# A change to a kernel

A Trainium2 kernel in raw Bass. Each change is traced through the code before it is run; then its result is given, and at the end why.

## The inputs

From the reference program:

~~~python
D_MODEL = 1024
BATCH = 1
SEQ = 512
DEPTH = 1
CHUNK = 64
POOL_GROUPS = 4
POOL_WINDOWS = (2, 4, 8, 16)
POOL_WIDTH = D_MODEL // 2
POOL_GROUP_DIM = POOL_WIDTH // POOL_GROUPS
SB_HEAD_DIM = 64
SB_HEADS = D_MODEL // 128
SB_WIDTH = SB_HEADS * SB_HEAD_DIM
SB_BLOCK = 128
MEM_LEN = 256
X_HEADS = 4
X_HEAD_DIM = D_MODEL // 16
X_WIDTH = X_HEADS * X_HEAD_DIM
N_BRANCHES = 3
D_FF = -(-8 * D_MODEL // (3 * 256)) * 256
RMS_EPS = 1e-6
IN_WIDTH = POOL_WIDTH + 3 * SB_WIDTH + X_WIDTH + N_BRANCHES * D_MODEL
DEPTH_2 = 2
N_MIXERS = 2
N_HGRN_LAYERS = (DEPTH_2 + 1) // 2
N_MLA_LAYERS = DEPTH_2 // 2
HGRN_EXPAND = 128
HGRN_HEADS = D_MODEL // HGRN_EXPAND
HGRN_VDIM = D_MODEL // HGRN_HEADS
HGRN_CHUNK = 64
MLA_HEADS = D_MODEL // 128
MLA_NOPE = 128
MLA_ROPE = 64
MLA_QK_HEAD = MLA_NOPE + MLA_ROPE
MLA_V_HEAD = 128
MLA_Q_LORA = D_MODEL // 4
MLA_KV_LORA = D_MODEL // 4
ROPE_THETA = 10000.0
Q_BLOCK = 128
D_FF_2 = 2816
FFN_CONV = 3
_drawn_inputs = setup_inputs
def setup_inputs(seed=0):
    out = dict(first_inputs(seed))
    for name, value in second_inputs(seed + 1).items():
        if name != "x":
            out[name + "_2"] = value
    return out
def setup_inputs(seed=0):
    import zlib
    import numpy as np
    out = dict(_drawn_inputs(seed))
    spreads = {}
    factors = {'pool_scale': 3.601,
     'norm_mem': 8.0,
     'norm_mix_post': 3.002,
     'norm_ffn_pre': 2.834,
     'norm_ffn_post': 4.221,
     'norm_mix_2': 5.392,
     'norm_ffn_2': 4.335,
     'hgrn_out_norm_2': 7.423,
     'mla_q_a_norm_2': 8.0,
     'mla_kv_a_norm_2': 8.0,
     'mla_q_norm_2': 8.0,
     'mla_k_norm_2': 8.0,
     'ffn_conv_b_2': 8.0}
    for name, (base, spread) in spreads.items():
        noise = np.random.default_rng([zlib.crc32(name.encode()), seed]).standard_normal(out[name].shape)
        drawn = base * np.exp(spread * noise) if base else spread * noise
        out[name] = __import__('jax').numpy.asarray(drawn.astype(out[name].dtype))
    for name, factor in factors.items():
        out[name] = (out[name] * factor).astype(out[name].dtype)
    return out
~~~

## The kernel

This version passes the check below. Parts that the changes do not touch are left out, as marked.

~~~python
from contextlib import ExitStack
import numpy as np
import concourse.bass as bass
from concourse import mybir
P = 128
S = 512
D = 1024
KD = D // P
M = 256
FF = 2816
NFF = FF // P
GROUPS = (12, NFF - 12)
# ... lines 13 to 15 left out
TILE = S
# ... lines 17 to 19 left out
SLOTS = 4
WIDE = 3
# ... lines 22 to 47 left out
class Signal:
    def __init__(self, sem):
        self.sem, self.n, self.table, self.counted = sem, 0, {}, False
    def mark(self, *event):
        self.n += 1
        assert self.table.setdefault(event, self.n) == self.n, event
        return self.sem, 1
    def at(self, *event):
        return self.sem, self.table[event] if self.counted else 0
class NoInstruction:
    def then_inc(self, sem, by):
        return self
# ... lines 60 to 68 left out
        self.unit, self.table, self.ahead = 0, None, False
    def wait_ge(self, sem, value):
        if self.real and self.met.get(id(sem), 0) < value:
            self.met[id(sem)] = value
            self.op.wait_ge(sem, value)
# ... lines 74 to 77 left out
class Memory:
    def __init__(self, nc, ctx):
# ... lines 80 to 84 left out
        self.h = sb("residual", KD * TILE)
# ... lines 86 to 92 left out
        self.rstd = sb("rstd", TILE)
        self.rstd2 = self.big[:, 19 * TILE:20 * TILE]
        self.small = sb("small", 64)
        self.g_bank = ctx.enter_context(nc.psum_tensor("ps_gemm", [P, 4 * 512], F32))
        self.a_bank = ctx.enter_context(nc.psum_tensor("ps_attend", [P, 4 * 512], F32))
        self.T = Signal(sem("s_tensor_done"))
        self.A = Signal(sem("s_scalar_done"))
        self.V = Signal(sem("s_vector_done"))
        self.U = Signal(sem("s_weights_used"))
        self.s_hi = sem("s_weights_high")
        self.s_lo = sem("s_weights_low")
        self.s_raw = [sem(f"s_weights_raw{j}") for j in range(SLOTS)]
# ... lines 105 to 110 left out
    def recount(self):
        for signal in (self.T, self.A, self.V, self.U):
# ... lines 113 to 118 left out
    def ab(self, b, w=512, off=0):
        return self.a_bank[:, b * 512 + off:b * 512 + off + w]
    def bank(self, b, w=512):
        return self.gb(b, w) if b < 4 else self.ab(b - 4, w)
    def big_tile(self, k, n=1):
        return self.big[:, k * TILE:(k + n) * TILE]
    def high_tile(self, k):
        return self.bigr[:, k * TILE:(k + 1) * TILE]
    def sq_tile(self, k, width=TILE):
        return self.sq[:, k * TILE:k * TILE + width]
def short_unit(m, u):
    return m.before <= u < m.before + N_SHORT
def high(m, s):
    if s.ahead:
        s.ahead = False
        return
    u = s.unit
    s.unit += 1
    if u >= m.n_units:
        return
    j, w = u % SLOTS, UNIT_S if short_unit(m, u) else UNIT
    s.wait_ge(m.s_raw[j], 16 * (u // SLOTS + 1))
# ... lines 141 to 146 stand in the diff
    t.wait_ge(m.s_lo, u + 1)
    return (u % SLOTS) * UNIT
def products(m, t, out, base, pairs, start=True, stop=True):
    for n, (blk, xh, xl) in enumerate(pairs):
        c = base + blk * P
        t.op.matmul(out, m.wh[:, c:c + P], xh, start=start and n == 0, stop=False, skip_group_check=True)
        t.op.matmul(out, m.wl[:, c:c + P], xh, start=False, stop=False, skip_group_check=True)
        ins = t.op.matmul(out, m.wh[:, c:c + P], xl, start=False, stop=stop and n == len(pairs) - 1,
                          skip_group_check=True)
    return ins
def pe_tile(m, t, event, out, xh, xl, quarters=range(4)):
    base = take_unit(m, t)
    w = TILE
    for q in quarters:
        pairs = [(kb, xh[:, kb * w:(kb + 1) * w], xl[:, kb * w:(kb + 1) * w]) for kb in (2 * q, 2 * q + 1)]
        ins = products(m, t, out, base, pairs, start=q == 0, stop=q == 3)
        if q == 3:
            ins.then_inc(*m.U.mark(*event))
            t.unit += 1
def pe_wide(m, t, kb, events, xh, xl):
    sl = slice(kb * TILE, (kb + 1) * TILE)
    bases = [take_unit(m, t, n) for n in range(WIDE)]
    for b, base in enumerate(bases):
        ins = products(m, t, m.gb(b), base, [(kb, xh[:, sl], xl[:, sl])], start=kb == 0, stop=kb == KD - 1)
        if kb == KD - 1:
            ins.then_inc(*m.U.mark(*events[b]))
    if kb == KD - 1:
        t.unit += WIDE
def pe_sum_over_partitions(m, t, event, out, src):
    t.op.matmul(out, m.col("ones", 0, P), src, start=True, stop=True).then_inc(*m.T.mark(*event))
def act_rstd(m, s, event, out, ps, size):
    s.op.activation(out, ps, ACT.Ln, bias=m.col("eps"), scale=1.0 / size).then_inc(*m.A.mark(*event, "ln"))
    s.wait_ge(*m.A.at(*event, "ln"))
    s.op.activation(out, out, ACT.Exp, scale=-0.5).then_inc(*m.A.mark(*event))
def act_operand(m, s, stage, j, src, hi, gain, width=TILE):
    s.op.activation(hi, src, ACT.Identity, scale=gain).then_inc(*m.A.mark(stage, "high", j))
    act_square(m, s, stage, j, src, width)
def act_square(m, s, stage, j, src, width=TILE):
# ... lines 185 to 189 left out
    s.op.activation(m.sq_tile(j % 2, width), src, ACT.Square).then_inc(*m.A.mark(stage, "square", j))
def dve_operand(m, v, stage, j, src, hi, lo, gain, width=TILE):
    v.wait_ge(*m.A.at(stage, "high", j))
    v.op.scalar_tensor_tensor(out=lo, in0=src, scalar=gain, in1=hi.bitcast(F32), op0=ALU.mult,
                              op1=ALU.subtract).then_inc(*m.V.mark(stage, "low", j))
    dve_square_sum(m, v, stage, j, width)
def dve_square_sum(m, v, stage, j, width=TILE):
# ... lines 197 to 199 left out
    if j > 1:
        v.wait_ge(*m.V.at(stage, "sum", j - 1))
    v.op.tensor_tensor(m.ss[:, 0:width], m.ss[:, 0:width], m.sq_tile(j % 2, width), ALU.add)\
        .then_inc(*m.V.mark(stage, "sum", j))
def residual_tile(m, j):
    sl = slice(j * TILE, (j + 1) * TILE)
    return m.h[:, sl], m.nh[:, sl], m.nl[:, sl]
def pe_norm_start(m, t, stage, events):
    for kb in range(KD):
        t.wait_ge(*m.V.at(stage, "low", kb))
# ... lines 210 to 222 stand in the diff
    return v.op.scalar_tensor_tensor(out=dst, in0=ps, scalar=scale, in1=m.rstd[:, 0:dst.shape[1]], op0=ALU.mult,
                                     op1=ALU.mult)
def pe_to_tokens(m, t, event, bank, src, blocks):
    for b in range(blocks):
        ins = t.op.transpose(bank[:, b * P:(b + 1) * P], src[:, b * P:(b + 1) * P], m.col("ident", 0, P))
    ins.then_inc(*m.T.mark(*event))
def memory_tiles(m, j):
    mem = m.big[:, 4 * TILE:8 * TILE]
    sl, lo = slice(j * M, (j + 1) * M), slice((KD + j) * M, (KD + j + 1) * M)
    return mem[:, sl], m.bigr[:, sl], m.bigr[:, lo]
def pe_memory(m, t):
    t.wait_ge(m.s_gains, 16)
    for j in range(4):
        base = take_unit(m, t)
        for kb in range(KD):
            _, hi, lo = memory_tiles(m, kb)
            t.wait_ge(*m.V.at("mem", "low", kb))
            ins = products(m, t, m.ab(j // 2, M, (j % 2) * M), base, [(kb, hi, lo)], start=kb == 0 and j % 2 == 0,
                           stop=kb == KD - 1)
        ins.then_inc(*m.U.mark("mem", j))
        t.unit += 1
    t.wait_ge(*m.V.at("mem", "sum", KD - 1))
    pe_sum_over_partitions(m, t, ("mem", "total"), m.ab(3, M), m.ss[:, 0:M])
def act_memory(m, s):
# ... lines 247 to 249 left out
    for j in range(KD):
        src, hi, _ = memory_tiles(m, j)
        act_operand(m, s, "mem", j, src, hi, m.col("g_mem", j), M)
        if j in (1, 3, 5):
            high(m, s)
    for _ in range(4):
        high(m, s)
    s.wait_ge(*m.T.at("mem", "total"))
    act_rstd(m, s, ("mem", "rstd"), m.rstd2[:, 0:M], m.ab(3, M), D)
def dve_memory(m, v):
    v.wait_ge(m.s_gains, 16)
    v.wait_ge(m.s_mem, 16)
    for j in range(KD):
        src, hi, lo = memory_tiles(m, j)
        dve_operand(m, v, "mem", j, src, hi, lo, m.col("g_mem", j), M)
def act_input(m, s):
    s.wait_ge(m.s_x, 16)
    for j in range(KD):
        src, hi, _ = residual_tile(m, j)
# ... lines 269 to 273 left out
def dve_input(m, v):
    v.wait_ge(m.s_x, 16)
    for j in range(KD):
        src, hi, lo = residual_tile(m, j)
        dve_operand(m, v, "in", j, src, hi, lo, m.col("g_mix_pre", j))
def dve_memory_values(m, v):
    v.wait_ge(*m.A.at("mem", "rstd"))
    for j in range(4):
        v.wait_ge(*m.U.at("mem", j))
# ... lines 283 to 290 left out
def act_memory_values(m, s):
    for j in range(2):
        s.wait_ge(*m.T.at("mem", "values", j))
        s.op.activation(m.big[:, (4 + j) * M:(5 + j) * M], m.ab(2, M), ACT.Copy).then_inc(*m.A.mark("mem", "values", j))
# ... lines 295 to 299 left out
    for _ in range(g + 1):
        src, dst = dst, (b if dst is a else a)
    return p, a, b, src, dst
def pe_pool(m, t, g):
    bank = pool_bank(g)
    *_, src, _ = pool_tiles(m, g)
    t.wait_ge(*m.V.at("pool", "mixed", g))
    t.op.matmul(m.gb(bank), m.col("w_mix", g * P, P), src, start=True, stop=True).then_inc(*m.T.mark("pool", g))
def act_pool(m, s, g):
# ... lines 309 to 311 left out
    s.op.activation(dst, m.gb(pool_bank(g)), ACT.Identity, scale=m.col("pool_scale", g))\
        .then_inc(*m.A.mark("pool", "scaled", g))
    s.wait_ge(*m.A.at("pool", "scaled", g))
    s.op.activation(m.bigr[:, o:o + TILE], dst, ACT.Copy).then_inc(*m.A.mark("pool", "high", g))
def dve_pool_low(m, v, g):
# ... lines 317 to 319 left out
    v.op.tensor_tensor(m.bigr[:, o + 4 * TILE:o + 5 * TILE], dst, m.bigr[:, o:o + TILE].bitcast(F32), ALU.subtract)\
        .then_inc(*m.V.mark("pool", "low", g))
def dve_pool(m, v, g):
    p, a, b, _, _ = pool_tiles(m, g)
    v.wait_ge(*m.U.at("pool", g))
    if g:
        v.wait_ge(*m.T.at("pool", g - 1))
        v.wait_ge(*m.V.at("pool", "low", g - 1))
# ... lines 328 to 344 left out
def pe_cross(m, t):
# ... lines 346 to 349 left out
    for tb in range(TB):
# ... lines 351 to 357 left out
        if tb < TB - 1:
            bank = pool_bank(tb + 1)
            if bank < 2:
                t.wait_ge(*m.V.at("cross", "q", bank))
# ... lines 362 to 380 left out
    for u in range(2):
        base = take_unit(m, t)
        for k in range(4):
            j = 4 * u + k
            t.wait_ge(*m.V.at("cross", "low", 1))
            t.wait_ge(*(m.A.at("cross", "kept", j - 4) if u else m.A.at("pool", "scaled", (k - 2) % 4)))
            pairs = [(2 * k + kb, m.high_tile(kb), m.high_tile(2 + kb)) for kb in range(2)]
            products(m, t, m.gb(k), base, pairs).then_inc(*(m.T.mark("cross", "kept", j) if k < 3 else
                                                            m.U.mark("cross", "kept", j)))
        t.unit += 1
def act_cross(m, s):
    _, _, _, prob, pt = cross_tiles(m)
# ... lines 393 to 412 left out
        s.op.activation(m.high_tile(j), m.ab(j), ACT.Copy).then_inc(*m.A.mark("cross", "high", j))
# ... lines 414 to 421 left out
def dve_cross(m, v):
    _, _, xq, prob, _ = cross_tiles(m)
# ... lines 424 to 434 left out
        v.op.tensor_scalar(nb, mx, -0.125, None, ALU.mult).then_inc(*m.V.mark("cross", "bias", tb))
# ... lines 436 to 455 left out
def pe_stick(m, t, i):
# ... lines 457 to 464 left out
        for kb in (0, 1, 3, 2):
# ... lines 466 to 468 left out
        for kb in range(TB):
# ... lines 470 to 475 left out
        for kb in range(TB):
# ... lines 477 to 484 left out
        for kb in range(TB):
# ... lines 486 to 510 left out
    base = take_unit(m, t)
    for half in range(2):
# ... lines 513 to 522 left out
        products(m, t, m.gb(2 + half), base, pairs).then_inc(*(m.U if half else m.T).mark("stick", "pooled", i, half))
    t.unit += 1
    values(1)
def act_stick(m, s, i):
    _, _, _, vtok, lg = stick_tiles(m)
# ... lines 528 to 540 left out
    def gates(half):
# ... lines 542 to 547 left out
        s.op.activation(m.sq_tile(half), m.sq_tile(half), ACT.Sigmoid).then_inc(*m.A.mark("stick", "gate2", i, half))
# ... lines 549 to 552 left out
    for _ in range(3):
# ... lines 554 to 557 left out
    s.op.activation(vtok, m.ab(3), ACT.Copy).then_inc(*m.A.mark("stick", "vtok", i))
# ... lines 559 to 568 left out
def dve_stick(m, v, i):
    q, k, vt, _, lg = stick_tiles(m)
# ... lines 571 to 577 left out
    def gates(half):
        v.wait_ge(*m.U.at("stick", "gate0", i, half))
        dve_scaled(m, v, keep[half], m.gb(0)).then_inc(*m.V.mark("stick", "gate0", i, half))
        v.wait_ge(*m.U.at("stick", "gate2", i, half))
        dve_scaled(m, v, m.sq_tile(half), m.gb(1)).then_inc(*m.V.mark("stick", "gate2", i, half))
        v.wait_ge(*m.A.at("stick", "gate2", i, half))
        v.wait_ge(*m.A.at("cross", "kept", 7))
        v.op.tensor_tensor(y(half), y(half), m.sq_tile(half), ALU.mult).then_inc(*m.V.mark("stick", "gated", i, half))
    def pooled(half):
        v.wait_ge(*(m.U if half else m.T).at("stick", "pooled", i, half))
# ... lines 588 to 592 left out
    for n, (name, dst) in enumerate((("q", q), ("k", k), ("v", vt))):
        v.wait_ge(*m.U.at("stick", name, i))
# ... lines 595 to 605 left out
    v.op.tensor_tensor(m.bigr[:, O_LOW + i * TILE:O_LOW + (i + 1) * TILE], m.ab(3),
                       m.bigr[:, O_HIGH + i * TILE:O_HIGH + (i + 1) * TILE].bitcast(F32), ALU.subtract)\
        .then_inc(*m.V.mark("stick", "low", i))
def pe_merge(m, t):
    for j in range(0, KD, 2):
        for n in range(2):
            t.wait_ge(*(m.V.at("merge", "gate", j - 2 + n) if j else m.V.at("stick", "gate0" if n == 0 else "gate2", 3, 1)))
            pe_tile(m, t, ("merge", "gate", j + n), m.gb(n), m.nh, m.nl)
        base = take_unit(m, t)
        t.wait_ge(*m.V.at("stick", "low", 3))
        for n in range(2):
# ... lines 617 to 619 left out
            products(m, t, m.gb(2 + n), base, pairs).then_inc(*(m.U if n else m.T).mark("merge", "out", j + n))
        t.unit += 1
def act_merge(m, s):
    for j in range(0, KD, 2):
        for n in range(2):
            high(m, s)
            s.tables(SIGMOID)
            s.wait_ge(*m.V.at("merge", "gate", j + n))
            s.op.activation(m.sq_tile(n), m.sq_tile(n), ACT.Sigmoid).then_inc(*m.A.mark("merge", "gate", j + n))
        high(m, s)
        for n in range(2):
            s.wait_ge(*m.V.at("merged", "all", j + n))
            s.op.activation(m.high_tile(j + n), m.big_tile(j + n), ACT.Copy).then_inc(*m.A.mark("merge", "high", j + n))
def dve_merge(m, v):
    for j in range(0, KD, 2):
        for n in range(2):
            v.wait_ge(*m.U.at("merge", "gate", j + n))
            if j:
                v.wait_ge(*m.V.at("merged", "all", j - 2 + n))
            dve_scaled(m, v, m.sq_tile(n), m.gb(n)).then_inc(*m.V.mark("merge", "gate", j + n))
        for n in range(2):
            y = m.big_tile(j + n)
            v.wait_ge(*(m.U if n else m.T).at("merge", "out", j + n))
            v.wait_ge(*m.A.at("merge", "gate", j + n))
# ... lines 644 to 647 left out
            v.op.tensor_tensor(y, y, m.sq_tile(n), ALU.add).then_inc(*m.V.mark("merged", "all", j + n))
            v.wait_ge(*m.A.at("merge", "high", j + n))
            v.op.tensor_tensor(m.high_tile(j + n + 8), y, m.high_tile(j + n).bitcast(F32), ALU.subtract)\
                .then_inc(*m.V.mark("merge", "low", j + n))
def pe_project_mix(m, t):
    t.wait_ge(*m.V.at("merge", "low", 7))
    for j in range(KD):
        if j < 4:
            t.wait_ge(*(m.V.at("merge", "gate", 6 + j) if j < 2 else m.V.at("merge", "gated", 4 + j)))
        else:
            t.wait_ge(*m.A.at("mixed", "kept", j - 4))
# ... lines 659 to 661 left out
def act_project_mix(m, s):
    for j in range(KD):
        f = m.big_tile(j)
        high(m, s)
        if j == 0:
            s.wait_ge(*m.V.at("merge", "low", 7))
        s.wait_ge(*m.U.at("mixed", j))
        s.op.activation(f, m.gb(j % 4), ACT.Copy).then_inc(*m.A.mark("mixed", "kept", j))
        s.wait_ge(*m.A.at("mixed", "kept", j))
# ... lines 671 to 673 left out
    act_rstd(m, s, ("mixed", "rstd"), m.rstd2, m.ab(3), D)
# ... lines 675 to 677 left out
def act_post_norm(m, s, stage, gain):
    for j in range(KD):
        src, hi, _ = residual_tile(m, j)
        s.wait_ge(*m.V.at(stage, "residual", j))
        act_operand(m, s, stage, j, src, hi, m.col(gain, j))
def dve_post_norm(m, v, before, stage, post_gain, gain):
    v.wait_ge(*m.A.at(before, "rstd"))
    for j in range(KD):
        f, (h, hi, lo) = m.big_tile(j), residual_tile(m, j)
# ... lines 687 to 689 left out
        v.op.tensor_tensor(h, h, f, ALU.add).then_inc(*m.V.mark(stage, "residual", j))
        if j:
            _, hi, lo = residual_tile(m, j - 1)
            dve_operand(m, v, stage, j - 1, m.h[:, (j - 1) * TILE:j * TILE], hi, lo, m.col(gain, j - 1))
    h, hi, lo = residual_tile(m, KD - 1)
    dve_operand(m, v, stage, KD - 1, h, hi, lo, m.col(gain, KD - 1))
def ffn_first(n, g, idx, half):
# ... lines 697 to 702 stand in the diff
    for g, count in enumerate(GROUPS):
        for idx in range(count):
            for half in range(2):
                b = 2 * (idx % 2) + half
                if ffn_first(n, g, idx, half):
                    continue
                if idx > 1:
                    t.wait_ge(*m.V.at(stage, "scaled", g, idx - 2, half))
                elif g and n == 0:
                    t.wait_ge(*m.A.at(stage, "kept", 0, b))
# ... lines 713 to 782 stand in the diff
            elif n == 0:
                s.wait_ge(*m.V.at(stage, "kept", g, j))
                act_square(m, s, stage + "out", j, m.big_tile(j))
            elif n == 1 and g:
                h, hi, _ = residual_tile(m, j)
                s.wait_ge(*m.V.at("mla", "residual", j))
                act_operand(m, s, "mla", j, h, hi, m.col("g_mix2_1", j))
        tile0 += count
    if n == 0:
        s.wait_ge(*m.T.at("ffn0out", "total"))
        act_rstd(m, s, ("ffn0out", "rstd"), m.rstd2, m.ab(3), D)
def dve_ffn(m, v, n):
    stage = f"ffn{n}"
    v.wait_ge(*m.A.at(stage, "rstd"))
# ... lines 797 to 805 stand in the diff
                    w = lambda tap: m.col(f"conv_w{n - 1}", 44 * tap + c)
                    v.wait_ge(*m.A.at(stage, "tap2", g, idx, half))
                    v.op.scalar_tensor_tensor(out=y[:, 1:S], in0=u[:, 0:S - 1], scalar=w(1), in1=y[:, 1:S], op0=ALU.mult,
                                              op1=ALU.add).then_inc(*m.V.mark(stage, "tap1", g, idx, half))
                    v.wait_ge(*m.V.at(stage, "tap1", g, idx, half))
                    v.op.scalar_tensor_tensor(out=y[:, 2:S], in0=u[:, 0:S - 2], scalar=w(0), in1=y[:, 2:S], op0=ALU.mult,
# ... lines 812 to 821 stand in the diff
            f, (h, _, _) = m.big_tile(j), residual_tile(m, j)
            if n == 0 and g:
                v.wait_ge(*ffn_out(m, stage, g, j))
                v.wait_ge(*m.A.at(stage, "kept", 0, KD - 1))
                v.op.tensor_tensor(f, f, m.bank(j), ALU.add).then_inc(*m.V.mark(stage, "kept", g, j))
                dve_square_sum(m, v, stage + "out", j)
            elif n == 1 and g:
                dve_residual(m, v, "mla", j, m.bank(j), ffn_out(m, stage, g, j), "g_mix2_1")
            elif n:
                v.wait_ge(*ffn_out(m, stage, g, j))
                if g:
                    v.wait_ge(*m.V.at(stage, "residual", 0, KD - 1))
                v.op.tensor_tensor(h, h, m.bank(j), ALU.add).then_inc(*m.V.mark(stage, "residual", g, j))
        tile0 += count
# ... lines 836 to 838 left out
def dve_residual(m, v, stage, j, ps, out, gain):
    h, _, _ = residual_tile(m, j)
    v.wait_ge(*out)
    v.op.tensor_tensor(h, h, ps, ALU.add).then_inc(*m.V.mark(stage, "residual", j))
    for k in ((j - 1,) if j < KD - 1 else (j - 1, j)):
        if k >= 0:
            src, hi, lo = residual_tile(m, k)
            dve_operand(m, v, stage, k, src, hi, lo, m.col(gain, k))
def pe_project_out(m, t, stage, first, rest):
    for j in range(WIDE, KD):
        if j == 3:
            t.wait_ge(*first)
        else:
            t.wait_ge(*m.V.at(stage, "residual", j - 4))
        pe_tile(m, t, (stage, "projected", j), m.gb(j % 4), *rest)
    for j in (4, 5, 6):
        t.wait_ge(*m.V.at(stage, "residual", j))
def act_project_out(m, s, stage, gain):
    for j in range(KD):
        if j >= WIDE:
            high(m, s)
        h, hi, _ = residual_tile(m, j)
        s.wait_ge(*m.V.at(stage, "residual", j))
        act_operand(m, s, stage, j, h, hi, m.col(gain, j))
def dve_project_out(m, v, stage, gain):
    for j in range(KD):
        dve_residual(m, v, stage, j, m.gb(j % 4), m.U.at(stage, "projected", j), gain)
def dve_lower_bounds(m, v):
    lb, e, oml = m.small[:, 16:24], m.small[:, 24:32], m.small[:, 32:40]
    raw = m.col("hgrn_lb", 0, 8)
    v.op.tensor_tensor(e, raw, raw, ALU.subtract).then_inc(*m.V.mark("bounds", "raw"))
# ... lines 870 to 874 left out
    v.op.tensor_tensor(lb, e, e, ALU.subtract).then_inc(*m.V.mark("bounds", "low"))
    v.wait_ge(*m.V.at("bounds", "low"))
# ... lines 877 to 884 left out
        self.key, self.qs, self.cum, self.sg, self.vt, self.vtok, self.diag, self.eg, self.kb, self.tmp, self.o = \
            (t(k) for k in range(11))
        self.xs = [t(11), t(12), t(17)]
        self.cross = m.big[:, 13 * TILE:13 * TILE + 768]
# ... lines 889 to 897 left out
def pe_attend(m, t, i):
    x = Head(m)
    t.wait_ge(*m.A.at("hgrn", "vtok", i))
    t.wait_ge(*m.V.at("hgrn", "kept", i, LAST))
# ... lines 902 to 906 left out
        ins = t.op.matmul(m.ab(3, b - a, (c + 1) * P), x.vtok[:, c * P:(c + 1) * P], x.cross[:, a:b], start=False,
                          stop=c == 2, skip_group_check=True)
# ... lines 909 to 912 left out
def pe_head(m, t, i):
    x = Head(m)
    def pair_scores(left, right, event, bank):
# ... lines 916 to 918 left out
        ins.then_inc(*m.T.mark(*event))
    if i:
        t.wait_ge(*m.V.at("hgrn", "v", i - 1))
        pe_tile(m, t, ("hgrn", "v", i), m.gb(2), m.nh, m.nl)
        pe_attend(m, t, i - 1)
        t.wait_ge(*m.V.at("hgrn", "g", i - 1))
    pe_tile(m, t, ("hgrn", "g", i), m.gb(3), m.nh, m.nl)
    t.wait_ge(*m.V.at("hgrn", "key", i))
    t.wait_ge(*m.A.at("hgrn", "q", i))
    if i:
        t.wait_ge(*m.V.at("hgrn", "kept", i - 1, LAST - 1))
    pair_scores(x.key, x.qs, ("hgrn", "own", i), 0)
    t.wait_ge(*m.V.at("hgrn", "factors", i, 0))
    t.wait_ge(*(m.A.at("hgrn", "o", i - 1) if i else m.A.at("hgrn", "rstd")))
# ... lines 933 to 939 left out
    last = i == KD - 1
    if not last:
        t.wait_ge(*m.V.at("hgrn", "f", i))
        pe_tile(m, t, ("hgrn", "f", i + 1), m.gb(0), m.nh, m.nl)
    else:
        t.wait_ge(*m.V.at("hgrn", "v", i))
        for kb in range(4):
            pe_project_step(m, t, kb)
    for n in range(1, len(LEVELS)):
        t.wait_ge(*m.V.at("hgrn", "factors", i, n))
        t.wait_ge(*(m.V.at("hgrn", "kept", i, n - 2) if n > 1 else m.V.at("hgrn", "kept_own", i)))
# ... lines 951 to 954 left out
            pe_tile(m, t, ("hgrn", "q", i + 1), m.gb(1), m.nh, m.nl, (n - 1,))
# ... lines 956 to 982 left out
def act_attend(m, s, i):
# ... lines 984 to 989 left out
    s.op.activation(x.o, m.ab(3), ACT.Copy).then_inc(*m.A.mark("hgrn", "o", i))
def act_finish(m, s, i):
# ... lines 992 to 998 left out
    s.op.activation(m.high_tile(i), x.o, ACT.Copy).then_inc(*m.A.mark("hgrn", "high_out", i))
def act_head(m, s, i):
# ... lines 1001 to 1009 left out
    s.op.activation(x.qs, x.qs, ACT.Silu).then_inc(*m.A.mark("hgrn", "q", i))
    if i:
        s.wait_ge(*m.V.at("hgrn", "g", i - 1))
        s.op.activation(x.sg, x.sg, ACT.Silu).then_inc(*m.A.mark("hgrn", "g", i - 1))
# ... lines 1014 to 1026 left out
    s.op.activation(x.vtok, m.ab(2), ACT.Copy).then_inc(*m.A.mark("hgrn", "vtok", i))
    last = i == KD - 1
# ... lines 1029 to 1032 left out
    s.op.activation(x.kb, x.kb, ACT.Exp).then_inc(*m.A.mark("hgrn", "to_end", i))
    for n in range(1, len(LEVELS)):
        if n + 2 < len(LEVELS):
            distances(n + 2)
        if n == 1:
            if not last:
                high(m, s)
            s.wait_ge(*m.T.at("hgrn", "cross", i))
# ... lines 1041 to 1047 stand in the diff
    s.tables(SILU)
    s.wait_ge(*m.V.at("hgrn", "g", KD - 1))
    s.op.activation(x.sg, x.sg, ACT.Silu).then_inc(*m.A.mark("hgrn", "g", KD - 1))
    act_attend(m, s, KD - 1)
    act_finish(m, s, KD - 1)
    for _ in range(WIDE):
        high(m, s)
    s.ahead = True
    act_project_out(m, s, "ffn1", "g_ffn2_0")
def dve_finish(m, v, i):
# ... lines 1058 to 1063 left out
    v.op.tensor_tensor(x.o, x.o, x.sg, ALU.mult).then_inc(*m.V.mark("hgrn", "gated", i))
    v.wait_ge(*m.A.at("hgrn", "high_out", i))
    v.op.tensor_tensor(m.high_tile(i + 8), x.o, m.high_tile(i).bitcast(F32), ALU.subtract)\
        .then_inc(*m.V.mark("hgrn", "low_out", i))
def dve_head(m, v, i):
    x = Head(m)
    def distances(n):
# ... lines 1071 to 1075 left out
        elif i:
            v.wait_ge(*m.T.at("hgrn", "pairs", i - 1, LAST - (LAST - n) % 3))
        v.op.tensor_tensor(x0, mid, g0, ALU.subtract)
        v.op.tensor_tensor(x1, g1, mid, ALU.subtract).then_inc(*m.V.mark("hgrn", "distances", i, n))
    def factors(n):
        w = LEVELS[n]
        (x0, x1), (k0, _), (_, q1) = halves(x.xs[n % 3], w), halves(x.key, w), halves(x.qs, w)
        v.wait_ge(*m.A.at("hgrn", "decays", i, n))
        v.op.tensor_tensor(x0, x0, k0, ALU.mult)
        v.op.tensor_tensor(x1, x1, q1, ALU.mult).then_inc(*m.V.mark("hgrn", "factors", i, n))
    def keep_level(n):
# ... lines 1087 to 1090 left out
        v.op.copy_predicated(part(x.diag), mask, part(m.ab(level_bank(n)))).then_inc(*m.V.mark("hgrn", "kept", i, n))
    def wait_only():
        v.op.tensor_copy(m.small[:, 48:49], m.small[:, 16:17])
    v.wait_ge(*m.U.at("hgrn", "f", i))
    dve_scaled(m, v, x.tmp, m.gb(0)).then_inc(*m.V.mark("hgrn", "f", i))
    v.wait_ge(*m.U.at("hgrn", "q", i))
# ... lines 1097 to 1101 left out
    v.op.tensor_scalar(x.key, x.tmp, -1.0, 1.0, ALU.mult, ALU.add).then_inc(*m.V.mark("hgrn", "key", i))
    v.op.tensor_scalar(x.tmp, x.tmp, 2.0 ** -63, None, ALU.max).then_inc(*m.V.mark("hgrn", "forget", i))
# ... lines 1104 to 1109 left out
    v.wait_ge(*m.U.at("hgrn", "v", i))
# ... lines 1111 to 1118 left out
    v.wait_ge(*m.U.at("hgrn", "g", i))
# ... lines 1120 to 1126 left out
    v.op.tensor_tensor(blocks(x.kb), end, blocks(x.cum), ALU.subtract).then_inc(*m.V.mark("hgrn", "to_end", i))
# ... lines 1128 to 1130 left out
    v.op.tensor_tensor(x.kb, x.kb, x.key, ALU.mult).then_inc(*m.V.mark("hgrn", "decayed", i))
# ... lines 1132 to 1135 left out
    for n in range(1, len(LEVELS)):
# ... lines 1137 to 1139 left out
        v.wait_ge(*(m.V.at("hgrn", "kept", i, n - 2) if n > 1 else m.V.at("hgrn", "kept_own", i)))
# ... lines 1141 to 1146 left out
    v.wait_ge(*m.V.at("hgrn", "kept", i, LAST - 1))
    wait_only()
    keep_level(LAST)
def dve_recurrence(m, v):
# ... lines 1151 to 1153 left out
    v.wait_ge(*m.A.at("hgrn", "rstd"))
# ... lines 1155 to 1158 left out
def act_rope(m, s):
    cos, sin, ang = m.big[0:64, 18 * TILE:19 * TILE], m.big[0:64, 19 * TILE:20 * TILE], m.big[0:64, 16 * TILE:17 * TILE]
    s.tables(TRIG)
    s.wait_ge(*m.V.at("rope", "angle"))
    s.op.activation(sin, ang, ACT.Sin)
    s.op.activation(cos, ang, ACT.Sin, scale=0.5).then_inc(*m.A.mark("rope", "half"))
def dve_rope(m, v):
# ... lines 1166 to 1181 left out
    v.op.tensor_scalar(k, k, magic, None, ALU.subtract).then_inc(*m.V.mark("rope", "reduced", 0))
# ... lines 1183 to 1194 left out
class Latent:
    def __init__(self, m):
        t = m.big_tile
        self.kr, self.krsq, self.krot = t(0), t(1), t(2)
        self.qn, self.qr, self.kn, self.krn, self.vt, self.vtok, self.tmp, self.qrr = (t(k) for k in range(3, 11))
        self.rq, self.rk, self.cos, self.sin = m.rstd[:, :], t(11), t(18), t(19)
        self.sqq, self.sqk, self.sqt = m.ss[:, :], m.sq_tile(0), m.sq_tile(1)
        self.probs = [m.big[:, 12 * TILE + o:12 * TILE + o + w] for o, w in ((0, 128), (128, 256), (384, 384), (768, 512))]
        self.pt = m.big[:, 15 * TILE:15 * TILE + ZW]
        self.high = lambda k: m.high_tile(k)
        self.low = lambda k: m.high_tile(4 + k)
def pe_latent(m, t):
    x = Latent(m)
    pe_norm_start(m, t, "mla", [("mla", "in", j) for j in range(WIDE)])
    pe_tile(m, t, ("mla", "in", 3), m.gb(3), m.nh, m.nl)
    t.wait_ge(*m.V.at("mla", "sum_in", 1))
    pe_sum_over_partitions(m, t, ("mla", "total_in", 1), m.ab(3), m.ss[:, :])
    t.wait_ge(*m.V.at("mla", "in", 0))
    pe_tile(m, t, ("mla", "in", 4), m.gb(0), m.nh, m.nl)
    t.wait_ge(*m.V.at("mla", "sum_in", 3))
    pe_sum_over_partitions(m, t, ("mla", "total_in", 3), m.ab(3), m.ss[:, :])
    t.wait_ge(*m.V.at("mla", "kr"))
    t.wait_ge(*m.A.at("mla", "rstd_in", 3))
    t.op.matmul(m.ab(3), m.col("swap", 0, P), x.kr, start=True, stop=True).then_inc(*m.T.mark("mla", "swap_k"))
# ... lines 1219 to 1225 stand in the diff
        dst = m.big_tile(2 + j) if j < 4 else x.kr
        s.wait_ge(*m.V.at("mla", "in", j))
        if j == 4:
            s.op.activation(x.krsq, x.kr, ACT.Square).then_inc(*m.A.mark("mla", "square_in", 4))
            return
        if j == 2:
            s.wait_ge(*m.T.at("mla", "total_in", 1))
        s.op.activation(m.sq_tile(1) if j % 2 else m.ss[:, :], dst, ACT.Square).then_inc(*m.A.mark("mla", "square_in", j))
        if j % 2:
# ... lines 1235 to 1238 left out
            for k in (j - 1, j):
                s.wait_ge(*m.V.at("mla", "normed_in", k))
                s.op.activation(x.high(k), m.big_tile(2 + k), ACT.Copy).then_inc(*m.A.mark("mla", "high_in", k))
def dve_latent(m, v):
    x = Latent(m)
    v.wait_ge(*m.A.at("mla", "rstd"))
    for j in range(5):
        dst = m.big_tile(2 + j) if j < 4 else x.kr
        v.wait_ge(*m.U.at("mla", "in", j))
        dve_scaled(m, v, dst, m.gb(j % 4)).then_inc(*m.V.mark("mla", "in", j))
        if j in (1, 3):
            v.wait_ge(*m.A.at("mla", "square_in", j))
            v.op.tensor_tensor(m.ss[:, :], m.ss[:, :], m.sq_tile(1), ALU.add).then_inc(*m.V.mark("mla", "sum_in", j))
            v.wait_ge(*m.A.at("mla", "rstd_in", j))
            for k in (j - 1, j):
                a = m.big_tile(2 + k)
# ... lines 1255 to 1257 left out
                v.op.tensor_tensor(x.low(k), a, x.high(k).bitcast(F32), ALU.subtract)\
# ... lines 1259 to 1261 left out
    dve_rotate(m, v, x.krot, x.kr, m.ab(3), m.big_tile(3), ("mla", "kr"), m.T.at("mla", "swap_k"), ("mla", "krot"))
def dve_rotate(m, v, dst, src, swapped, tmp, ready, swap, event):
# ... lines 1264 to 1266 left out
    v.op.tensor_tensor(dst[R64, :], src[R64, :], x.cos[R64, :], ALU.mult).then_inc(*m.V.mark(*event, "cos"))
    v.wait_ge(*swap)
    v.op.tensor_tensor(tmp[R64, :], swapped[R64, :], x.sin[R64, :], ALU.mult).then_inc(*m.V.mark(*event, "sin"))
    v.wait_ge(*m.V.at(*event, "sin"))
    v.op.tensor_tensor(dst[R64, :], dst[R64, :], tmp[R64, :], ALU.add).then_inc(*m.V.mark(*event))
def pe_front(m, t, h):
    x = Latent(m)
    for b in range(4):
        base = take_unit(m, t)
# ... lines 1276 to 1283 left out
        products(m, t, m.gb(b), base, [(kb, x.high(blk0 + kb), x.low(blk0 + kb)) for kb in range(2)])\
            .then_inc(*m.U.mark("mla", "front", h, b))
        t.unit += 1
def act_front(m, s, h):
    x = Latent(m)
    for _ in range(4):
        high(m, s)
    s.wait_ge(*m.U.at("mla", "front", h, 1))
# ... lines 1292 to 1296 left out
    s.wait_ge(*m.U.at("mla", "front", h, 2))
# ... lines 1298 to 1302 left out
    s.op.activation(x.qr, m.gb(1), ACT.Copy).then_inc(*m.A.mark("mla", "q", h))
def dve_front(m, v, h):
    x = Latent(m)
    v.wait_ge(*m.A.at("mla", "square_q", h, 1))
    v.op.tensor_tensor(x.sqq, x.sqq, x.sqt, ALU.add).then_inc(*m.V.mark("mla", "sum_q", h))
    v.wait_ge(*m.A.at("mla", "square_k", h))
    v.op.tensor_tensor(x.sqk, x.sqk, x.krsq, ALU.add).then_inc(*m.V.mark("mla", "sum_k", h))
    v.wait_ge(*m.U.at("mla", "front", h, 3))
# ... lines 1311 to 1314 left out
    v.op.tensor_copy(x.vt, m.gb(3)).then_inc(*m.V.mark("mla", "v", h))
# ... lines 1316 to 1348 left out
    v.op.tensor_tensor(x.krn[R64, :], x.krot[R64, :], x.rk[R64, :], ALU.mult).then_inc(*m.V.mark("mla", "k_rope", h))
# ... lines 1350 to 1353 left out
def act_values(m, s, h):
# ... lines 1355 to 1358 left out
    s.op.activation(x.vtok, m.gb(3), ACT.Copy).then_inc(*m.A.mark("mla", "vtok", h))
def pe_scores(m, t, h):
    x = Latent(m)
    t.wait_ge(*m.V.at("mla", "normed", h))
    for qb in range(TB):
        n = (qb + 1) * P
        if h:
            t.wait_ge(*(m.V.at("mla", "kept", h - 1) if qb == 3 else m.A.at("mla", "pt", h - 1)))
# ... lines 1367 to 1387 left out
        v.op.tensor_reduce(mx[:, qb:qb + 1], m.ab(qb, (qb + 1) * P), AX_X, ALU.max).then_inc(*m.V.mark("mla", "max", h, qb))
# ... lines 1389 to 1395 left out
        ins = v.op.tensor_scalar(x.probs[qb], x.probs[qb], sm[:, qb:qb + 1], None, ALU.mult)
# ... lines 1397 to 1401 left out
        for kb in range(qb + 1):
# ... lines 1403 to 1405 left out
def act_probs(m, s, h):
# ... lines 1407 to 1410 left out
    s.op.activation(x.pt, m.ab(0, ZW), ACT.Copy).then_inc(*m.A.mark("mla", "pt", h))
# ... lines 1412 to 1415 left out
    for kb in range(TB):
        w = S - kb * P
        ins = t.op.matmul(m.ab(3, w, kb * P), x.vtok[:, kb * P:(kb + 1) * P], x.pt[:, ZOFF[kb]:ZOFF[kb] + w],
                          start=kb == 0, stop=kb == 3, skip_group_check=True)
    ins.then_inc(*m.T.mark("mla", "out", h))
def act_keep(m, s, h):
    s.wait_ge(*m.T.at("mla", "out", h))
    s.op.activation(m.high_tile(8 + h), m.ab(3), ACT.Copy).then_inc(*m.A.mark("mla", "kept", h))
def dve_keep(m, v, h):
    v.wait_ge(*m.A.at("mla", "kept", h))
    v.op.tensor_tensor(m.high_tile(16 + h), m.ab(3), m.high_tile(8 + h).bitcast(F32), ALU.subtract)\
        .then_inc(*m.V.mark("mla", "kept", h))
def pe_latent_step(m, t, kb):
    t.wait_ge(*m.V.at("mla", "kept", kb))
# ... lines 1430 to 1447 left out
    for kb in range(4):
# ... lines 1449 to 1456 left out
def act_heads(m, s):
# ... lines 1458 to 1471 left out
    for _ in range(WIDE):
        high(m, s)
    s.ahead = True
# ... lines 1475 to 1494 left out
    pe_ffn(m, t, 0)
    pe_post_ffn(m, t)
    pe_recurrence(m, t)
    pe_ffn(m, t, 1)
    pe_latent(m, t)
    pe_heads(m, t)
    pe_ffn(m, t, 2)
# ... lines 1502 to 1508 stand in the diff
        act_stick(m, s, i)
    act_merge(m, s)
    act_project_mix(m, s)
    act_post_norm(m, s, "ffn0", "g_ffn_pre")
    act_ffn(m, s, 0)
    act_post_norm(m, s, "hgrn", "g_mix2_0")
    act_recurrence(m, s)
# ... lines 1516 to 1540 left out
def gpsimd_program(m, g):
    for u in range(m.n_units):
        j, w = u % SLOTS, UNIT_S if short_unit(m, u) else UNIT
        sl = slice(j * UNIT, j * UNIT + w)
        g.wait_ge(m.s_hi, u + 1)
        g.op.tensor_tensor(m.wl[:, sl], m.raw[:, sl], m.wh[:, sl].bitcast(F32), ALU.subtract).then_inc(m.s_lo, 1)
def sync_program(m, q):
    q.op.dma_start(m.par[:, 0:FIRST_COLS], m.dram_par[:, 0:FIRST_COLS]).then_inc(m.s_gains, 16)
    q.op.dma_start(m.big[:, 4 * TILE:8 * TILE], m.dram_memory).then_inc(m.s_mem, 16)
    for u in range(m.n_units):
        j, w = u % SLOTS, UNIT_S if short_unit(m, u) else UNIT
        src, k = unit_source(m, u)
        if u >= SLOTS:
            q.wait_ge(m.s_lo, u - SLOTS + 1)
# ... lines 1555 to 1560 left out
    for j in range(KD):
        sl = slice(j * TILE, (j + 1) * TILE)
        q.wait_ge(*m.V.at("ffn2", "residual", 1, j))
        q.op.dma_start(m.dram_out[:, sl], m.h[:, sl]).then_inc(m.s_out, 16)
    q.wait_ge(m.s_out, 16 * KD)
def weight_units(w):
# ... lines 1567 to 1570 left out
    def ffn(w_in, w_down):
# ... lines 1572 to 1594 left out
    hgrn = w["hgrn_w_in_2"][0]
# ... lines 1596 to 1603 left out
    mla = w["mla_w_in_2"][0]
    full += [tile(mla, j * P) for j in range(4)] + [tile(mla, 4 * P, 64)]
    before = len(full)
# ... lines 1607 to 1658 left out
def build(nc, n_full, before):
    dram = lambda name, shape, dt=F32, kind="ExternalInput": nc.dram_tensor(name, shape, dt, kind=kind).ap()
    with ExitStack() as ctx:
        m = Memory(nc, ctx)
        m.n_units, m.before = n_full + N_SHORT, before
# ... lines 1664 to 1676 left out
        def _(sync):
            sync_program(m, Lane(sync))
        @block.gpsimd
        def _(gpsimd):
            gpsimd_program(m, Lane(gpsimd))
        @block.scalar
        def _(scalar):
            scalar_program(m, Lane(scalar))
        @block.vector
        def _(vector):
            vector_program(m, Lane(vector))
        @block.tensor
        def _(tensor):
# ... lines 1690 to 1694 left out
    full, short, before = weight_units(w)
# ... lines 1696 to 1708 left out
~~~

## The check

Each version is built for the chip and then run in the instruction-level simulator with its race detector on. The run must end, and the outputs must be finite and agree with the reference within bounds. A version can fail by a data race, a semaphore race, a deadlock, NaN or inf, wrong values, a read of memory that it has not written, or a refusal by the build. The simulator fills memory that was never written with NaN and refuses most reads of bytes that still belong to an earlier tile.

## Change 1, to the kernel above

~~~diff
--- before.py
+++ after.py
@@ -141,6 +141,11 @@
     if u >= SLOTS:
         s.wait_ge(m.U.sem, u - SLOTS + 1)
     s.op.activation(m.wh[:, j * UNIT:j * UNIT + w], m.raw[:, j * UNIT:j * UNIT + w], ACT.Copy).then_inc(m.s_hi, 1)
+def unit_of(m, *event):
+    return m.U.table[event] - 1
+def high_to(m, s, u):
+    while s.unit <= min(u, m.n_units - 1):
+        high(m, s)
 def take_unit(m, t, ahead=0):
     u = t.unit + ahead
     t.wait_ge(m.s_hi, u + 1)
@@ -210,13 +215,15 @@
         pe_wide(m, t, kb, events, m.nh, m.nl)
     t.wait_ge(*m.V.at(stage, "sum", KD - 1))
     pe_sum_over_partitions(m, t, (stage, "total"), m.ab(3), m.ss[:, :])
-def act_norm_start(m, s, stage):
-    for _ in range(1 + WIDE):
-        high(m, s)
-    s.ahead = True
+def act_norm_start(m, s, stage, first):
+    first = unit_of(m, *first)
+    high_to(m, s, first + WIDE + 1)
     s.tables(LOGEXP)
     s.wait_ge(*m.T.at(stage, "total"))
     act_rstd(m, s, (stage, "rstd"), m.rstd[:, :], m.ab(3), D)
+    if not stage.startswith("ffn"):
+        high_to(m, s, first + 2 * WIDE)
+        s.ahead = True
 def dve_scaled(m, v, dst, ps, scale=1.0):
     if scale == 1.0:
         return v.op.tensor_tensor(dst, ps, m.rstd[:, 0:dst.shape[1]], ALU.mult)
@@ -697,6 +704,22 @@
     return g == 0 and 2 * idx + half < WIDE
 def ffn_operand(m, idx):
     return m.high_tile(idx), m.high_tile(idx + 12)
+def ffn_y(m, n, idx, half):
+    return m.ab(2 * (idx % 2) + half) if n else m.big_tile(8 + 2 * (idx % 2) + half)
+def ffn_gate(m, idx):
+    return m.big_tile(8 + 2 * (idx % 2))
+def ffn_product(m, n, idx):
+    return ffn_y(m, n, idx, 1) if n else ffn_gate(m, idx)
+def pe_down_bank_free(m, t, n, g, b):
+    stage, count = f"ffn{n}", GROUPS[g]
+    if b < 4:
+        t.wait_ge(*m.V.at(stage, "scaled", g, count - 2 + b // 2, b % 2))
+    elif n:
+        t.wait_ge(*m.V.at(stage, "low", g, count - 2 + (b - 4) // 2))
+    elif g:
+        t.wait_ge(*m.A.at(stage, "kept", 0, b))
+    else:
+        t.wait_ge(*m.A.at(stage, "rstd"))
 def pe_ffn(m, t, n):
     stage = f"ffn{n}"
     pe_norm_start(m, t, stage, [(stage, "up", 0, k // 2, k % 2) for k in range(WIDE)])
@@ -713,70 +736,75 @@
                 elif g:
                     t.wait_ge(*m.V.at(stage, "residual", 0, b))
                 pe_tile(m, t, (stage, "up", g, idx, half), m.gb(b), m.nh, m.nl)
-        for idx in range(count - 2):
+        bases = take_unit(m, t), take_unit(m, t, 1)
+        quads = ((0, 1), (2, 3), (4, 5, 6, 7)) if n else ((4, 5, 6, 7), (0, 1, 2, 3))
+        for quad in quads:
+            for idx in range(2):
+                t.wait_ge(*m.V.at(stage, "low", g, idx))
+                for b in quad:
+                    if idx == 0:
+                        pe_down_bank_free(m, t, n, g, b)
+                    ins = products(m, t, m.bank(b), bases[idx], [(b, *ffn_operand(m, idx))], start=idx == 0, stop=False)
+                if quad == quads[-1]:
+                    ins.then_inc(*m.U.mark(stage, "down", g, idx))
+        t.unit += 2
+        for idx in range(2, count - 2):
             base = take_unit(m, t)
             t.wait_ge(*m.V.at(stage, "low", g, idx))
             for b in range(KD):
-                if idx == 0 and b < 4:
-                    t.wait_ge(*m.V.at(stage, "scaled", g, count - 2 + b // 2, b % 2))
-                elif idx == 0 and g and n == 0:
-                    t.wait_ge(*m.A.at(stage, "kept", 0, b))
-                elif idx == 0 and g:
-                    t.wait_ge(*m.V.at(stage, "residual", 0, b))
-                elif idx == 0:
-                    t.wait_ge(*m.A.at(stage, "rstd"))
-                ins = products(m, t, m.bank(b), base, [(b, *ffn_operand(m, idx))], start=idx == 0, stop=False)
+                ins = products(m, t, m.bank(b), base, [(b, *ffn_operand(m, idx))], start=False, stop=False)
             ins.then_inc(*m.U.mark(stage, "down", g, idx))
             t.unit += 1
         bases = take_unit(m, t), take_unit(m, t, 1)
         t.wait_ge(*m.V.at(stage, "low", g, count - 1))
+        if n:
+            for b in range(KD):
+                ins = products(m, t, m.bank(b), bases[0], [(b, *ffn_operand(m, count - 2))], start=False, stop=False)
+            ins.then_inc(*m.U.mark(stage, "down", g, count - 2))
         for b in range(KD):
-            ins = products(m, t, m.bank(b), bases[0], [(b, *ffn_operand(m, count - 2))], start=False, stop=False)
-            if b == KD - 1:
-                ins.then_inc(*m.U.mark(stage, "down", g, count - 2))
+            if not n:
+                ins = products(m, t, m.bank(b), bases[0], [(b, *ffn_operand(m, count - 2))], start=False, stop=False)
+                if b == KD - 1:
+                    ins.then_inc(*m.U.mark(stage, "down", g, count - 2))
             products(m, t, m.bank(b), bases[1], [(b, *ffn_operand(m, count - 1))], start=False)\
                 .then_inc(*(m.T if b < KD - 1 else m.U).mark(stage, "out", g, b))
         t.unit += 2
 def ffn_out(m, stage, g, b):
     return (m.T if b < KD - 1 else m.U).at(stage, "out", g, b)
-def ffn_y(m, idx, half):
-    return m.big_tile(8 + 2 * (idx % 2) + half)
 def act_ffn(m, s, n):
     stage = f"ffn{n}"
-    act_norm_start(m, s, stage)
+    act_norm_start(m, s, stage, (stage, "up", 0, 0, 0))
     tile0 = 0
     for g, count in enumerate(GROUPS):
         s.tables(SILU)
         for idx in range(count):
-            gate = ffn_y(m, idx, 0)
             for half in range(2):
-                y, c = ffn_y(m, idx, half), 22 * half + tile0 + idx
-                if not ffn_first(n, g, idx, half):
-                    high(m, s)
+                y, c = ffn_y(m, n, idx, half), 22 * half + tile0 + idx
                 s.wait_ge(*m.V.at(stage, "scaled", g, idx, half))
                 if n:
-                    if g or idx > 1:
-                        s.wait_ge(*m.V.at(stage, "product" if half else "low", *((g, idx - 2) if idx > 1 else
-                                                                                 (g - 1, GROUPS[0] - 2 + idx))))
+                    if idx > 1:
+                        s.wait_ge(*(m.V.at(stage, "low", g, idx - 2) if half else m.A.at(stage, "silu", g, idx - 2)))
+                    elif g:
+                        s.wait_ge(*m.V.at(stage, "residual", 0, 4 + 2 * idx + half))
                     s.op.activation(y, m.sq_tile(half), ACT.Identity, bias=m.col(f"conv_b{n - 1}", c),
                                     scale=m.col(f"conv_w{n - 1}", 88 + c)).then_inc(*m.A.mark(stage, "tap2", g, idx, half))
+                high_to(m, s, unit_of(m, stage, "up", g, idx, half) + SLOTS)
                 if half == 0:
                     if n:
                         s.wait_ge(*m.V.at(stage, "tap0", g, idx, half))
-                    s.op.activation(gate, gate, ACT.Silu).then_inc(*m.A.mark(stage, "silu", g, idx))
+                    s.op.activation(ffn_gate(m, idx), y, ACT.Silu).then_inc(*m.A.mark(stage, "silu", g, idx))
             s.wait_ge(*m.V.at(stage, "product", g, idx))
             if g:
                 s.wait_ge(*ffn_out(m, stage, 0, KD - 1))
-            s.op.activation(m.high_tile(idx), gate, ACT.Copy).then_inc(*m.A.mark(stage, "high", g, idx))
+            s.op.activation(m.high_tile(idx), ffn_product(m, n, idx), ACT.Copy).then_inc(*m.A.mark(stage, "high", g, idx))
         if g:
             s.tables(LOGEXP)
-        for idx in range(count - 1):
-            high(m, s)
-            if n == 1 and g == 0 and idx == 8:
-                act_rope(m, s)
+        last = unit_of(m, stage, "out", g, KD - 1)
+        if n == 1 and g == 0:
+            high_to(m, s, last - 3)
+            act_rope(m, s)
+        high_to(m, s, last + (SLOTS - 1 if n else SLOTS - 2))
         for j in range(KD):
-            if j == (KD - 3 if n else KD - 1):
-                high(m, s)
             if n == 0 and g == 0:
                 s.wait_ge(*ffn_out(m, stage, g, j))
                 s.op.activation(m.big_tile(j), m.bank(j), ACT.Copy).then_inc(*m.A.mark(stage, "kept", g, j))
@@ -797,9 +825,9 @@
     tile0 = 0
     for g, count in enumerate(GROUPS):
         for idx in range(count):
-            gate = ffn_y(m, idx, 0)
+            x = ffn_product(m, n, idx)
             for half in range(2):
-                b, y, u, c = 2 * (idx % 2) + half, ffn_y(m, idx, half), m.sq_tile(half), 22 * half + tile0 + idx
+                b, y, u, c = 2 * (idx % 2) + half, ffn_y(m, n, idx, half), m.sq_tile(half), 22 * half + tile0 + idx
                 v.wait_ge(*m.U.at(stage, "up", g, idx, half))
                 dve_scaled(m, v, u if n else y, m.gb(b)).then_inc(*m.V.mark(stage, "scaled", g, idx, half))
                 if n:
@@ -812,10 +840,10 @@
                                               op1=ALU.add).then_inc(*m.V.mark(stage, "tap0", g, idx, half))
             v.wait_ge(*m.A.at(stage, "silu", g, idx))
             v.wait_ge(*m.V.at(stage, "tap0" if n else "scaled", g, idx, 1))
-            v.op.tensor_tensor(gate, gate, ffn_y(m, idx, 1), ALU.mult).then_inc(*m.V.mark(stage, "product", g, idx))
+            v.op.tensor_tensor(x, ffn_gate(m, idx), ffn_y(m, n, idx, 1), ALU.mult).then_inc(*m.V.mark(stage, "product", g, idx))
             hi, lo = ffn_operand(m, idx)
             v.wait_ge(*m.A.at(stage, "high", g, idx))
-            v.op.tensor_tensor(lo, gate, hi.bitcast(F32), ALU.subtract).then_inc(*m.V.mark(stage, "low", g, idx))
+            v.op.tensor_tensor(lo, x, hi.bitcast(F32), ALU.subtract).then_inc(*m.V.mark(stage, "low", g, idx))
         if n == 1 and g == 0:
             dve_rope(m, v)
         for j in range(KD):
@@ -1041,7 +1069,7 @@
             s.op.activation(x.cross, m.ab(1, 768), ACT.Copy).then_inc(*m.A.mark("hgrn", "cross", i))
 def act_recurrence(m, s):
     x = Head(m)
-    act_norm_start(m, s, "hgrn")
+    act_norm_start(m, s, "hgrn", ("hgrn", "f", 0))
     act_lower_bounds(m, s)
     for i in range(KD):
         act_head(m, s, i)
@@ -1219,7 +1247,7 @@
     t.wait_ge(*m.V.at("mla", "low_in", 3))
 def act_latent(m, s):
     x = Latent(m)
-    act_norm_start(m, s, "mla")
+    act_norm_start(m, s, "mla", ("mla", "in", 0))
     for j in range(5):
         if j >= WIDE:
             high(m, s)
@@ -1502,7 +1530,7 @@
 def scalar_program(m, s):
     act_memory(m, s)
     act_input(m, s)
-    act_norm_start(m, s, "in")
+    act_norm_start(m, s, "in", ("cross", "q", 0))
     act_memory_values(m, s)
     act_cross(m, s)
     for i in range(4):
~~~

### Trace

1. The diff, hunk by hunk.
- `unit_of`, `high_to` are new: a unit number from `m.U.table`, and a loop of `high` up to an absolute unit.
- `act_norm_start` takes `first`; `high_to(first + 4)` comes before the rstd, and for non-FFN stages `high_to(first + 6)` and `ahead` come after it.
- `ffn_y` for n > 0 becomes PSUM `m.ab(0..3)` (banks 4..7). The gate is big tile 8 or 10, and the product for n > 0 is in PSUM.
- `pe_down_bank_free` collects the bank waits.
- `pe_ffn`: the first two down units are processed by groups of banks; the last two are split by n.
- `act_ffn`: new tap2 waits, `high_to` in place of counted `high`, and `act_rope` moved.
- `dve_ffn`: product and low use `ffn_product`.
- The callers of `act_norm_start` pass events.

2. `unit_of` returns `m.U.table[event] - 1`. Is each U mark one unit? `high` already waits `m.U.sem >= u - SLOTS + 1`, so one mark per unit in unit order is the existing rule. `pe_tile` and `pe_wide` mark in order. In the new first pair, both marks come in the last quad, idx 0 before idx 1, with `t.unit += 2` after. The order holds. The table must be filled by the tensor trace before the scalar trace calls `unit_of`, or the lookup raises KeyError. Lines 113 to 118 and 1664 to 1676, which fix this order, are left out.

3. How far ahead was the old conversion? Memory has 4 units, and `act_memory` calls `high` 3 + 4 = 7 times, so entering "in" at first unit F = 4, `s.unit` is F + 3 (lines 269 to 273 are left out). Four more gave F..F+6. The new `high_to(first + 2 * WIDE)` also ends at F + 6 and sets `ahead`. The old FFN confirms the lead: entering at F+3, +4 = F+7, +21 - 1 = F+27, +11 + 1 = F+39, while group 0 has 24 + 12 = 36 units, so the lead is 3 again. Group 1: F2+3, +20, +9 + 1 = F2+33 against 30 units, lead 3. The plain `high` calls in the hgrn and mla bodies therefore start from the same count as before. A pending `ahead` met inside `high_to` costs one turn of the loop only, since `s.unit` is tested again.

4. Does `high_to(F + 4)` before the rstd hang? Unit F+4 waits U >= F+1, the mark of unit F in `pe_wide` at kb = 7. That needs units F..F+2 converted, done earlier in the same ACT stream, and V "low" for all tiles, whose ACT operands were issued before `act_norm_start`. Unit F+6 waits U >= F+3, also met by `pe_wide`, before "total". Closed. For "in", ("cross","q",0) must be the first wide event; that list is left out, though `pe_cross` treats cross q as occupying banks 0 and 1, which fits.

5. FFN upward units. After scaled(g, idx, half) ACT runs `high_to(up + 4)`; the last of these waits U >= up + 1, already implied by the scaled wait. First trip: unit F+4 after F. Middle trip: idx 5, half 0, unit F+10 brings F+14. Last: idx 11, half 1, unit F+23 brings F+27. Product(idx) needs only up unit 2*idx+1, converted before. The first down pair takes F+24 and F+25, converted by then. No cycle.

6. Down units, n = 1, g = 0: `last` = F+35. `high_to(last - 3)` reaches F+32, waiting U >= F+29, down idx 4. All highs are earlier on ACT and the lows follow them on DVE, so PE can go on. `act_rope` waits for DVE's angle, which follows DVE's last low. `high_to(last + 3)` reaches F+38 and waits U >= F+35, the mark of down idx 10, which for n > 0 comes before any "out" product. For n = 0 the limit is last + 2, waiting U >= F+34, idx 9. Closed. Group 1 then enters with F2+2 or F2+3; `pe_tile` idx 0 needs F2 only, and scaled brings F2+4. The next norm start after ffn0 is absolute, so the shorter lead there is made up. After ffn2 `min(u, m.n_units - 1)` ends the loop.

7. PSUM y, n > 0, reuse inside a group. tap2 half 0 of idx writes the bank of idx-2 half 0; its last user is silu(idx-2), waited as `m.A.at(stage, "silu", g, idx - 2)`, and silu itself followed tap0. Half 1's last user is low(idx-2), waited too. For idx 2 that is ab(0) and ab(1); for idx 11, ab(2) and ab(3).

8. First uses. g = 0: ab(3) held "total", read by `act_rstd` earlier on ACT; scaled waits for the rstd's signal, and tap2 waits for scaled, so the read is complete. Other a_bank readers precede the residual work that led to this norm. g = 1: tap2 waits residual(0, 4 + 2*idx + half), exactly bank 4..7 in turn, after DVE's read of that bank. Closed.

9. Bank collisions. The Trainium skill's PSUM page says that two engines on one bank and quadrant at once raise an error. DVE taps on half 0 are complete before ACT's tap2 on half 1, since ACT waits for tap0 before silu. silu reads half 0 while DVE scales half 1. product(idx) writes half 1 after silu(idx), and ACT's high waits for product. Low then reads half 1 after high. ACT's tap2 of idx+1 uses the other pair of banks. No overlap found.

10. Operand rules. The same page lets a VectorE instruction take one tensor input from PSUM. Taps: in0 `u` SBUF, in1 `y` PSUM. Product: gate SBUF, y PSUM, output PSUM fp32. Low: x PSUM, hi SBUF. Each has one, and the writes are 4-byte. No GpSimd operand moved to PSUM.

11. Gate tile: silu(idx) writes big tile 8 or 10, last read by product(idx-2). ACT has waited that product before high(idx-2). For n = 0 the gate equals y at half 0, so silu is in place and the product is as before.

12. PE writes over y banks. Banks 4 and 5 wait low(g, count-2), and 6 and 7 low(g, count-1). Counts 12 and 10 are even, so these are the last users of those pairs. Banks 0..3 wait scaled of the matching idx. The removed residual(0, b) wait for banks 4..7 is implied by tap2, then the taps, then low. For n = 0 g = 1, kept(0, b) is kept for b 4..7, and g = 0 waits for rstd.

13. Accumulation. Each bank gets `start=True` only at idx 0, and idx 1 follows in the same quad, so no group is restarted. Engine-written data in banks 4..7 is overwritten by `start`, whatever the written bits. Every bank still receives idx 0 to count-1 once: the two-branch tail covers count-2 for both n, then count-1. The U mark of idx 0 in the last quad follows all its reads, since matmuls complete in order.

14. Rope move: DVE's rope comes before its residuals, and ACT reaches `act_rope` after PE downs that do not wait for residuals. The SILU table is set again at g = 1. Tiles 16 to 19 do not meet gate tiles 8 and 10.

15. Nothing printed fails. The riskiest access is tap2 of group 1 writing banks 4..7, closed by `s.wait_ge(*m.V.at(stage, "residual", 0, 4 + 2 * idx + half))`. What remains is the unseen order of counting and the unseen event list of stage "in". The forecast is a pass.

Verdict before the run: it passes the check (chance of passing: 83 in 100).

### Result

The version failed with a data race.

~~~text
PsumBankConflict: PSUM bank conflict (core 0): PE WRITE(ps_gemm) and the earlier DVE READ(ps_gemm) both use PSUM bank 2, partitions 0-31, and nothing orders them: the earlier instruction is DVE instruction #1045 and engine PE is only synchronized with DVE instructions through #1044.
Prior Instruction I-6026 : DVE TensorTensor wait:S[s_tensor_done]>=185 out=[dt.float32@residual_set+1024:[[4096, 128], [1, 512]]] in=[dt.float32@residual_set+1024:[[4096, 128], [1, 512]], dt.float32@ps_gemm_set+1024:[[2048, 128], [1, 512]]] op=AluOpType.add  update:S[s_vector_done]++1
Current Instruction I-14082 :  PE Matmult out=[dt.float32@ps_gemm_set+1024:[[2048, 128], [1, 512]]] in=[dt.float32r@normed_high_set:[[4096, 128], [1, 512]], dt.float32r@weights_high_set+2048:[[4096, 128], [1, 128]]] start_tensor_calc=True stop_tensor_calc=False tile_size=(128, 128) tile_position=(0, 0) 
~~~

## Trying a fix

The message names a PE matmul with `start_tensor_calc=True`, reading `normed_high` tile 0 and weight slot 2, into bank 2: the third matmul group of `pe_wide` at kb = 0. The earlier DVE #1045 adds bank 2 to residual tile 2. In `dve_residual` for "mla", low 0 is issued inside j = 1, so PE's wait for low 0 does not cover residual 2. Before the change, the third next-stage weight was converted at `j == (KD - 3 if n else KD - 1)`, after ACT had waited for residual 4, which ordered bank 2 indirectly. Now `high_to(m, s, last + (SLOTS - 1 if n else SLOTS - 2))` converts it before the loop. A repair must order PE after residual 2. A wait in `pe_latent` does so directly and keeps the early conversion; `pe_project_out` already waits for its own three banks.

~~~diff
--- before.py
+++ after.py
@@ -1234,4 +1234,5 @@
 def pe_latent(m, t):
     x = Latent(m)
+    t.wait_ge(*m.V.at("mla", "residual", 2))
     pe_norm_start(m, t, "mla", [("mla", "in", j) for j in range(WIDE)])
     pe_tile(m, t, ("mla", "in", 3), m.gb(3), m.nh, m.nl)
~~~

Residuals 0 and 1 precede low 0 on DVE, and the new wait adds residual 2, so banks 0 to 2 are all free before `pe_wide`. No deadlock is expected: residual 2 needs outputs that PE has already issued, and low 0 needs an ACT operand whose preceding conversions wait only for the mark of down unit count - 2. No mark or unit count changes. The remaining risk is a later fault in latent attention or ffn2 that this stop hid. Chance of passing: 86 in 100.

The patched version passed the check.

The run confirms that ordering PE after residual 2 clears the conflict and that no later fault fails this check; the patched version was not run on a chip. The patch cures the fault and keeps the early conversion. It gives up the overlap of the six bank 0 and 1 matmuls with residual 2; a wait inside `pe_wide` before bank 2 would keep it. The forecast's "wait only for the mark" is too narrow: `high` also waits for `m.s_raw[j]`.

## Why change 1 failed

The deciding rule, that two engines on one PSUM bank and quadrant need ordering, is in the Trainium skill's PSUM page. What protected bank 2 before the change was `take_unit`, which requires the third unit's conversion before any product of `pe_wide`. On a chip the hazard is real, but six matmuls precede the bank 2 write, so whether the accesses would overlap is not known from these runs.

The trace in hindsight. No step visited the hand-over of banks 0 to 2 from the "mla" residuals to the next `pe_wide`. Step 6 computed what `high_to(last + 3)` waits for, but used it for deadlock alone. Step 3 compared how many units were converted, and step 4 asked only whether `high_to` hangs; neither asked which ACT waits had preceded the removed `high(m, s)` at j = 5. Step 9's "No overlap found" covered only the `ps_attend` banks. Step 15's "Nothing printed fails" is false.

Setting `t.wait_ge(*m.V.at(stage, "low", kb))` beside the printed `dve_residual` would have shown bank 2 uncovered once the conversion moved. The unit counts of steps 3 and 6 hold.

To carry over. When a change moves an instruction that another engine waits for, such as a weight conversion on ACT, to an earlier place, list the waits that used to stand before it: a consumer of its signal may have relied on them for unrelated memory, here a PSUM bank.
